# A change to a kernel

A Trainium2 kernel in Tile. Each change is traced through the code before it is run; then its result is given, and at the end why.

## The inputs

From the reference program:

~~~python
D_MODEL = 1024
BATCH = 1
SEQ = 512
DEPTH = 1
GRID_W = 64
CTX_LEN = 256
RMS_EPS = 1e-6
SSD_HEAD_DIM = 64
SSD_WIDTH = D_MODEL
SSD_HEADS = SSD_WIDTH // SSD_HEAD_DIM
SSD_GROUPS = 2
SSD_STATE = 128
SSD_CONV = 3
SSD_CHUNK = 128
SSD_XBC = SSD_WIDTH + 2 * SSD_GROUPS * SSD_STATE
POOL_WINDOWS = (2, 4, 8, 16)
POOL_WIDTH = D_MODEL // 2
POOL_GROUP_DIM = POOL_WIDTH // len(POOL_WINDOWS)
NA_HEAD_DIM = 64
NA_WIDTH = D_MODEL // 2
NA_HEADS = NA_WIDTH // NA_HEAD_DIM
NA_KH = 8
NA_KW = 16
MIX_WIDTH = SSD_WIDTH + POOL_WIDTH + NA_WIDTH
IN_WIDTH = SSD_WIDTH + SSD_XBC + 2 * SSD_HEADS + POOL_WIDTH + 3 * NA_WIDTH
PEER_HEADS = 8
PEER_NKEYS = 128
PEER_EXPERTS = PEER_NKEYS * PEER_NKEYS
PEER_QDIM = 256
PEER_TOPK = 16
PEER_BLOCK = 128
kernel_name = 'hybrid_ssd_pool_natten_peer_dit'
_drawn_inputs = setup_inputs
def setup_inputs(seed: int = 0) -> dict:
    key = jax.random.key(seed)
    ks = jax.random.split(key, 24)
    L, D = DEPTH, D_MODEL
    nrm = lambda k, shape, s: jax.random.normal(k, shape, jnp.float32) * s
    dt0 = jnp.exp(jax.random.uniform(ks[9], (L, 2, SSD_HEADS), jnp.float32, math.log(1e-3), math.log(1e-1)))
    dt_bias = dt0 + jnp.log(-jnp.expm1(-dt0))
    return {
        'x': nrm(ks[0], (BATCH, SEQ, D), 1.0),
        'c': nrm(ks[1], (BATCH, D), 1.0),
        'ctx': nrm(ks[2], (BATCH, CTX_LEN, D), 1.0),
        'c_ctx': nrm(ks[3], (D,), 0.5),
        'ada_w': nrm(ks[4], (L, D, 6 * D), 0.5 * D ** -0.5),
        'ada_b': nrm(ks[5], (L, 6 * D), 0.01),
        'norm1_g': 1.0 + nrm(ks[6], (L, D), 0.01),
        'w_in': nrm(ks[7], (L, D, IN_WIDTH), D ** -0.5),
        'conv_w': nrm(ks[8], (L, SSD_CONV, SSD_XBC), SSD_CONV ** -0.5),
        'conv_b': nrm(ks[10], (L, SSD_XBC), 0.01),
        'a_log': jnp.log(jax.random.uniform(ks[11], (L, 2, SSD_HEADS), jnp.float32, 1.0, 16.0)),
        'dt_bias': dt_bias,
        'd_skip': 1.0 + nrm(ks[12], (L, SSD_HEADS), 0.1),
        'ssd_norm_g': 1.0 + nrm(ks[13], (L, SSD_WIDTH), 0.01),
        'pool_w': nrm(ks[14], (L, len(POOL_WINDOWS), POOL_GROUP_DIM, POOL_GROUP_DIM), POOL_GROUP_DIM ** -0.5),
        'pool_scale': 1.0 + nrm(ks[15], (L, POOL_WIDTH), 0.1),
        'na_rpb': nrm(ks[16], (L, NA_HEADS, 2 * NA_KH - 1, 2 * NA_KW - 1), 0.02),
        'w_out': nrm(ks[17], (L, MIX_WIDTH, D), MIX_WIDTH ** -0.5),
        'norm2_g': 1.0 + nrm(ks[18], (L, D), 0.01),
        'peer_wq': nrm(ks[19], (L, D, PEER_HEADS * PEER_QDIM), D ** -0.5),
        'peer_keys': nrm(ks[20], (L, PEER_HEADS, 2, PEER_NKEYS, PEER_QDIM // 2), (PEER_QDIM // 2) ** -0.5),
        'peer_u': nrm(ks[21], (L, PEER_EXPERTS, D), D ** -0.5),
        'peer_v': nrm(ks[22], (L, PEER_EXPERTS, D), PEER_TOPK ** -0.5),
        'final_g': 1.0 + nrm(ks[23], (D,), 0.01),
    }
def setup_inputs(seed=0):
    import zlib
    import numpy as np
    out = dict(_drawn_inputs(seed))
    spreads = {}
    factors = {'ctx': 3.932,
     'c_ctx': 3.865,
     'ada_b': 5.026,
     'norm1_g': 8.0,
     'conv_b': 64.0,
     'd_skip': 47.216,
     'ssd_norm_g': 64.0,
     'pool_scale': 3.921,
     'na_rpb': 64.0,
     'norm2_g': 64.0,
     'final_g': 34.655}
    for name, (base, spread) in spreads.items():
        noise = np.random.default_rng([zlib.crc32(name.encode()), seed]).standard_normal(out[name].shape)
        drawn = base * np.exp(spread * noise) if base else spread * noise
        out[name] = __import__('jax').numpy.asarray(drawn.astype(out[name].dtype))
    for name, factor in factors.items():
        out[name] = (out[name] * factor).astype(out[name].dtype)
    return out
~~~

## The kernel

This version passes the check below. Parts that the changes do not touch are left out, as marked.

~~~python
import numpy as np
from contextlib import ExitStack
import concourse.bass as bass
import concourse.tile as tile
from concourse import mybir
F32 = mybir.dt.float32
F32R = mybir.dt.float32r
F16 = mybir.dt.float16
I32 = mybir.dt.int32
U32 = mybir.dt.uint32
AF = mybir.ActivationFunctionType
ALU = mybir.AluOpType
AX = mybir.AxisListType
PSUM = bass.MemoryType.PSUM
P = 128
D = 1024
KB = D // P
SEQ = 512
CTX = 256
NTOK = SEQ + CTX
NX = SEQ // P
NT = NTOK // P
NH = 16
# ... lines 24 to 35 left out
C_ID, C_U, C_L, C_SU, C_SL, C_ONE, C_SEL = 0, 128, 256, 384, 512, 640, 768
# ... lines 37 to 57 left out
def _poolcnt():
    t = np.arange(SEQ)
    out = np.zeros((4, SEQ), np.float32)
    for i, w in enumerate(WINDOWS):
# ... lines 62 to 64 left out
    return np.ascontiguousarray(np.broadcast_to(out.reshape(1, 4 * SEQ), (P, 4 * SEQ)))
def layout(i):
# ... lines 67 to 77 left out
    ab = np.zeros((P, 3, 512), np.float32)
    b = f["ada_b"][0].reshape(3, 4, 512)
    for j in range(4):
        ab[32 * j] = b[:, j]
        ab[32 * j + 1] = b[:, j]
    A["ada_b"] = ab[:, 1:].reshape(P, 2 * 512)
# ... lines 84 to 93 left out
    rows = np.concatenate([f["a_log"][0].reshape(32), f["dt_bias"][0].reshape(32), f["d_skip"][0]])
    A["rowv"] = np.broadcast_to(rows[None], (P, 80))
    A["rowg"] = np.broadcast_to(np.concatenate([f["norm2_g"][0], f["final_g"]])[None], (P, 2048))
# ... lines 97 to 106 left out
    for v, g in enumerate((0, 1, 3)):
        for ci in range(16):
            c = g * 16 + ci
            cs = min(max(c - 8, 0), 48)
            for kc in range(cs, cs + 16):
# ... lines 112 to 128 left out
def build(tc, A, out, dbg=None):
    nc = tc.nc
    V, S, G, PE = nc.vector, nc.scalar, nc.gpsimd, nc.tensor
# ... lines 132 to 135 left out
    class Pools:
        def __init__(self):
            self.st = ExitStack()
        def sb(self, name, bufs=1, side="left"):
            with tc.using_default_side(side):
                return self.st.enter_context(tc.tile_pool(name=name, bufs=bufs))
        def ps(self, name, bufs=1, side="left"):
            with tc.using_default_side(side):
                return self.st.enter_context(tc.tile_pool(name=name, bufs=bufs, space=PSUM))
        def close(self):
            self.st.close()
    def split(hi, lo, full, eng=None, lows=None):
        S.activation(hi, full, AF.Copy)
        def low():
            (eng or V).tensor_tensor(lo, full, hi.bitcast(F32), ALU.subtract)
        if lows is None:
# ... lines 152 to 154 left out
    def mm3(ps, ah, al, bh, bl, start, stop):
        PE.matmul(ps, ah, bh, start=start, stop=False)
        PE.matmul(ps, ah, bl, start=False, stop=False)
        PE.matmul(ps, al, bh, start=False, stop=stop)
    class Stream:
        def __init__(self):
            self.raw, self.spl, self.i, self.j = [], [], 0, 0
        def extend(self, pools, tag, nraw, nspl, side):
            if nraw:
                self.raw += [pools.sb("wraw" + tag, bufs=nraw, side=side)] * nraw
            if nspl:
                self.spl += [pools.sb("wspl" + tag, bufs=nspl, side=side)] * nspl
# ... lines 167 to 171 left out
            nc.sync.dma_start(raw if len(src.shape) == 2 else raw.rearrange("p (k c) -> p k c", k=src.shape[1]), src)
            return raw
        def split(self, raw, nk, eng=None, lows=None):
            ws = self.spl[self.j % len(self.spl)]
            self.j += 1
            h = ws.tile([P, 1024], F32R, name="wh")
            l = ws.tile([P, 1024], F32R, name="wl")
            split(h, l, raw, eng, lows)
            return h.rearrange("p (k c) -> p k c", k=nk), l.rearrange("p (k c) -> p k c", k=nk)
    def wstream(pools, tag, nraw, nspl, side):
        st = Stream()
        st.extend(pools, tag, nraw, nspl, side)
        return st.load, st.split
    def kpc(src):
        return src.rearrange("(k p) c -> p k c", p=P)
    root = Pools()
    pers = root.sb("pers")
    cc = pers.tile([P, KB, 32], F32, name="cc")
    nc.sync.dma_start(cc, A["cc"].rearrange("p (k c) -> p k c", k=KB))
    cst = pers.tile([P, NCST], F32, name="cst")
    nc.scalar.dma_start(cst[:, 0:P], A["cst"][:, 0:P])
    ident = cst[:, C_ID:C_ID + P]
    U_in, L_in = cst[:, C_U:C_U + P], cst[:, C_L:C_L + P]
    SU, SL, ONE = cst[:, C_SU:C_SU + P], cst[:, C_SL:C_SL + P], cst[:, C_ONE:C_ONE + P]
    colv = pers.tile([P, 92], F32, name="colv")
    rowv = pers.tile([P, 80], F32, name="rowv")
    n1g, n2g, sng = colv[:, 0:8], colv[:, 8:16], colv[:, 16:24]
    convw, convb, pscale = colv[:, 24:60], colv[:, 60:72], colv[:, 72:76]
    epsc = pers.tile([P, 1], F32, name="epsc")
    V.memset(epsc, EPS)
    mod = pers.tile([P, 2, 512], F32, name="mod")
    mod1T = pers.tile([P, KB, 2, 2], F32, name="mod1T")
    sc1T = pers.tile([P, KB, 2], F32, name="sc1T")
    sc2T = pers.tile([P, KB], F32, name="sc2T")
    sh2T = pers.tile([P, KB], F32, name="sh2T")
# ... lines 207 to 212 stand in the diff
    act_d = tc.dram_tile([len(AHEAD), P, TD], F32, name="act_d")
    def rstd_of(pool, ssq, n, width):
        std = pool.tile([P, n], F32, name="std")
        S.activation(std, ssq, AF.Sqrt, bias=epsc, scale=1.0 / width)
        r = pool.tile([P, n], F32, name="rstd")
        V.reciprocal(r, std)
        return r
    def rsqrt_of(pool, ssq, width):
        m = pool.tile([P, 1], F32, name="rqm")
        u = pool.tile([P, 1], F32, name="rqu")
        r = pool.tile([P, 1], F32, name="rqr")
        V.tensor_scalar(m, ssq, 1.0 / width, EPS, ALU.mult, ALU.add)
        V.tensor_scalar(u.bitcast(I32), m.bitcast(I32), 1, None, ALU.logical_shift_right)
        V.tensor_scalar(r.bitcast(I32), u.bitcast(I32), -1.0, float(0x5f3759df), ALU.mult, ALU.add)
        V.tensor_scalar(m, m, -0.5, None, ALU.mult)
        for _ in range(3):
            V.scalar_tensor_tensor(u, r, m, r, ALU.mult, ALU.mult)
            V.scalar_tensor_tensor(r, u, 1.5, r, ALU.add, ALU.mult)
        return r
    nap = Pools()
    na1 = nap.sb("na1")
    kT = na1.tile([P, 4, NTOK], F32, name="kT")
    qT = na1.tile([P, 4, SEQ], F32, name="qT")
    vc = na1.tile([P, 2, 512], F32, name="vc")
    ssdp = Pools()
    si = ssdp.sb("ssdin", side="right")
    xsn = si.tile([P, NT, D], F32, name="xsn")
    Bn = si.tile([P, NT, 256], F32, name="Bn")
    BT = si.tile([P, 2, 770], F32, name="BT")
    CT = si.tile([P, 2, SEQ], F32, name="CT")
    dtn = si.tile([P, 2, NT, NH], F32, name="dtn")
    an = si.tile([P, 2, NT, NH], F32, name="an")
    gp = Pools()
    up = gp.sb("uT")
# ... lines 247 to 249 left out
    ws.extend(gp, "G", 3, 2, "left")
    wload, wspl = ws.load, ws.split
    gps = Pools()
    psG = gps.ps("psG", bufs=6)
    psT = gps.ps("psT", bufs=2)
    ucp = Pools()
    upc = ucp.sb("uTc")
    uch = upc.tile([P, KB, CTX], F32R, name="uch")
    ucl = upc.tile([P, KB, CTX], F32R, name="ucl")
    ap_ = Pools()
    ws.extend(ap_, "A", 0, 1, "left")
    a1 = ap_.sb("a1")
# ... lines 262 to 268 left out
    for t in range(NT):
        src = A["x"][t * P:(t + 1) * P, :] if t < NX else A["ctx"][(t - NX) * P:(t - NX + 1) * P, :]
# ... lines 271 to 273 left out
    S.activation(a1.tile([P, 1], F32, name="warm"), epsc, AF.Sqrt)
# ... lines 275 to 279 left out
    def x_T(t):
        for q4 in range(2):
            pt = psT.tile([P, 4, P], F32, name="pt")
            for j in range(4):
                kb = q4 * 4 + j
                PE.transpose(pt[:, j, :], xin[t][:, kb * P:(kb + 1) * P], ident)
# ... lines 286 to 288 left out
            else:
                S.activation(dst, pt, AF.Copy)
    slots = [xsn[:, t, :] for t in range(NT)] + [ap.rearrange("p a b -> p (a b)")[:, 0:1024] for ap in (Bn, BT, CT)]
    a_todo = [(q, kp) for q in range(4) for kp in range(4)]
    a_raw, raws, spls = {}, {}, {}
    def a_load(n=1):
        for _ in range(n):
            if a_todo:
                q, kp = a_todo.pop(0)
# ... lines 298 to 303 left out
    def a_mm(q, kp):
        w = a_raw.pop((q, kp))
        for k2 in range(2):
            for i in range(2):
                j = 2 * k2 + i
                PE.matmul(aps[32 * j:32 * j + 32, q % 2 * 256:q % 2 * 256 + 256], cc[:, 2 * kp + k2, :], w[:, k2, i, :],
# ... lines 310 to 316 left out
    def a_mod(q):
# ... lines 318 to 320 left out
        for i in range(2):
            PE.transpose(pt[:, i, :], m[:, i * P:(i + 1) * P], ident)
# ... lines 323 to 325 left out
        bias = colv[:, 76:92].rearrange("p (k s) -> p k s", s=2)[:, ks].unsqueeze(3).broadcast_to([P, 2, 2, 2])
        V.tensor_tensor(mt, pv[:, 1], bias, ALU.add)
        V.tensor_tensor(mt, mt, pv[:, 0], ALU.add)
        V.scalar_tensor_tensor(sc1T[:, ks], mt[:, :, 1, :], 1.0, n1g[:, ks].unsqueeze(2).broadcast_to([P, 2, 2]), ALU.add, ALU.mult)
    ulow = {}
    def u_high(kb):
        uf = a1.tile([P, NTOK], F32, name="uf", bufs=2)
        for cond, cs in ((0, slice(0, SEQ)), (1, slice(SEQ, NTOK))):
            V.tensor_scalar(uf[:, cs], xT[:, kb, cs], sc1T[:, kb, cond:cond + 1], mod1T[:, kb, 0, cond:cond + 1], ALU.mult, ALU.add)
        ulow[kb] = []
        split(uh[:, kb, :], ul[:, kb, :], uf[:, :SEQ], G, ulow[kb])
        split(uch[:, kb, :], ucl[:, kb, :], uf[:, SEQ:], V, ulow[kb])
    def u_low(kb):
        for f in ulow.pop(kb):
            f()
    wlow = {}
    def w_split(cb):
        spls[cb] = wspl(raws.pop(cb), KB, None, wlow.setdefault(cb, []))
    def w_low(cb):
        wlow.pop(cb)[0]()
    def mm_xc(px, pc, h, l, k):
        s, e = k == 0, k == KB - 1
        PE.matmul(px, h[:, k, :], uh[:, k, :], start=s, stop=False)
        PE.matmul(pc, h[:, k, :], uch[:, k, :], start=s, stop=False)
        PE.matmul(px, h[:, k, :], ul[:, k, :], start=False, stop=False)
        PE.matmul(pc, h[:, k, :], ucl[:, k, :], start=False, stop=False)
        PE.matmul(px, l[:, k, :], uh[:, k, :], start=False, stop=e)
        PE.matmul(pc, l[:, k, :], uch[:, k, :], start=False, stop=e)
# ... lines 354 to 375 left out
    order.close()
    early = list(zip(pxs, pcs))
    for nm, ap in (("uh", uh), ("ul", ul), ("uch", uch), ("ucl", ucl)):
        dump(nm, ap.bitcast(F32))
    ws.keep(3, 2)
    ap_.close()
# ... lines 382 to 391 left out
    def projN(c0, nt):
        accs = [psG.tile([P, 512], F32, name="acc") for _ in range(nt)]
        for kk in range(4):
            h, l = wspl(wload(kpc(A["w_in"][kk * 256:(kk + 1) * 256, c0:c0 + 512])), 2)
            for t in range(nt):
                for k2 in range(2):
                    k = kk * 2 + k2
                    ah_, al_, tx = (uh, ul, t) if t < NX else (uch, ucl, t - NX)
# ... lines 400 to 402 left out
    adp = Pools()
    ad1 = adp.sb("ad1")
    def ada_bank(bank, pool):
        adab = pool.tile([P, 512], F32, name="adab")
        nc.scalar.dma_start(adab, A["ada_b"][:, (bank - 1) * 512:bank * 512])
        ps = psG.tile([P, 512], F32, name="acc")
        for k in range(KB):
            for jj in range(2):
                w = xin[(2 * k + jj) % NT]
                nc.sync.dma_start(w, A["ada_w"][k * P:(k + 1) * P, (bank - 1) * 2048 + jj * 1024:(bank - 1) * 2048 + (jj + 1) * 1024])
                for j2 in range(2):
                    j = jj * 2 + j2
                    PE.matmul(ps[32 * j:32 * j + 32, :], cc[:, k, :], w[:, j2 * 512:(j2 + 1) * 512],
# ... lines 416 to 420 left out
        for q in range(4):
            PE.transpose(pt[:, q, :], m[:, q * P:(q + 1) * P], ident)
        yield pt.rearrange("p m (j r) -> p j m r", r=32)
    def ada_rest():
        for r in ada_bank(1, ad1):
            if r is not None:
                V.tensor_copy(jm(sh2T), r[:, 2:4, :, 0])
            yield
        for r in ada_bank(2, ad1):
            if r is not None:
# ... lines 431 to 433 left out
    cvp = Pools()
    tp = cvp.sb("tmpC", bufs=2, side="right")
# ... lines 436 to 441 left out
    def dt_part():
        dtx = tp.tile([P, 2, NT, NH], F32, name="dtx", bufs=1)
# ... lines 444 to 448 left out
        def dir_bc(ap, n):
            return ap.rearrange("p (d h) -> p d h", d=2).unsqueeze(2).broadcast_to([P, 2, n, NH])
        pds = (psG.tile([P, 512], F32, name="acc")[0:64, :], psG.tile([P, 512], F32, name="acc")[0:64, 0:CTX])
        for k in range(KB):
            for hl in range(2):
                for pd, us in zip(pds, ((uh, ul), (uch, ucl))):
                    PE.matmul(pd, whl[:, k], us[hl][:, k, :], start=k + hl == 0, stop=k == KB - 1 and hl == 1)
        dts = tp.tile([64, NTOK], F32, name="dts", bufs=1)
        S.activation(dts[:, :SEQ], pds[0], AF.Copy)
        S.activation(dts[:, SEQ:], pds[1], AF.Copy)
        yield
        pt = psT.tile([P, 4, P], F32, name="pt").rearrange("p a b -> p (a b)")
        for t in range(NT):
            PE.transpose(pt[:, t * 64:(t + 1) * 64], dts[:, t * P:(t + 1) * P], ident[0:64, 0:64])
# ... lines 463 to 466 left out
        t1, t2, t3 = (tp.tile([P, 2 * NT * NH], F32, name=nm, bufs=1) for nm in ("sp1", "sp2", "sp3"))
        V.scalar_tensor_tensor(t1, sx, -1.0, sx, ALU.mult, ALU.max)
        S.activation(t1, t1, AF.Exp, scale=-1.0)
        V.tensor_scalar(t2, t1, 2.0, None, ALU.add)
        V.reciprocal(t2, t2)
        V.tensor_tensor(t1, t1, t2, ALU.mult)
        V.tensor_tensor(t2, t1, t1, ALU.mult)
        V.tensor_scalar(t3, t2, 2.0 / 17, None, ALU.mult)
        for n in (15, 13, 11, 9, 7, 5, 3):
            V.scalar_tensor_tensor(t3, t3, 2.0 / n, t2, ALU.add, ALU.mult)
        V.scalar_tensor_tensor(t3, t3, 2.0, t1, ALU.add, ALU.mult)
        V.scalar_tensor_tensor(dtn.rearrange("p d t h -> p (d t h)"), sx, 0.0, t3, ALU.max, ALU.add)
        ah = tp.tile([P, 32], F32, name="ah", bufs=1)
        S.activation(ah, rowv[:, 0:32], AF.Exp)
        V.tensor_scalar(ah, ah, -1.0, None, ALU.mult)
        V.tensor_tensor(an, dtn, dir_bc(ah, NT), ALU.mult)
        dump("dtn", dtn)
    dtp = dt_part()
    for cb in range(12):
# ... lines 486 to 490 left out
        S.activation(xp[:, 1:513], px, AF.Copy)
        S.activation(xp[:, 515:771], pc[:, :CTX], AF.Copy)
# ... lines 493 to 503 left out
        for j in range(4):
            PE.transpose(pt[:, j, :], sT[:, j * P:(j + 1) * P], ident)
        V.tensor_copy(dst[:, 0:4, :], pt)
        pt = psT.tile([P, 4, P], F32, name="pt")
        for j in range(2):
            PE.transpose(pt[:, j, :], sT[:, 514 + j * P:514 + (j + 1) * P], ident)
        S.activation(dst[:, 4:6, :], pt[:, 0:2, :], AF.Copy)
# ... lines 511 to 513 left out
    cvp.close()
    plp = Pools()
    pl1 = plp.sb("pl1", side="right")
    pl2 = plp.sb("pl2", bufs=3, side="right")
# ... lines 518 to 521 left out
    def pool_out(b, src, dst):
        pp = psG.tile([P, 512], F32, name="acc")
        PE.matmul(pp, pw[:, b, :], src[:, 8:520], start=True, stop=True)
        S.activation(dst[:, 8:520], pp, AF.Copy, scale=pscale[:, b:b + 1])
        nc.scalar.dma_start(mix_d[8 + b], dst[:, 8:520])
    for b in range(4):
        pcnt = pl2.tile([P, SEQ], F32, name="pcnt")
        nc.scalar.dma_start(pcnt, A["pcnt"][:, b * SEQ:(b + 1) * SEQ])
        px, _ = projT(A["w_in"][:, PL0 + b * P:PL0 + (b + 1) * P], False)
        next(ada, None)
        pl = pl2.tile([P, LP], F32, name="pl")
        G.memset(pl[:, 0:8], 0.0)
        G.memset(pl[:, 520:528], 0.0)
        S.activation(pl[:, 8:520], px, AF.Copy)
        a, bb = pl2.tile([P, LP], F32, name="pa"), pl2.tile([P, LP], F32, name="pb")
        G.tensor_tensor(a[:, 1:528], pl[:, 0:527], pl[:, 1:528], ALU.add)
        cur, nxt = a, bb
        for w in WINDOWS[1:b + 1]:
            d, lo = w // 4, w // 2
            G.tensor_tensor(nxt[:, lo:LP - lo], cur[:, lo - d:LP - lo - d], cur[:, lo + d:LP - lo + d], ALU.add)
            cur, nxt = nxt, cur
        G.tensor_tensor(nxt[:, 8:520], cur[:, 8:520], pcnt, ALU.mult)
        G.tensor_tensor(nxt[:, 8:520], nxt[:, 8:520], pl[:, 8:520], ALU.subtract)
        pend.append((b, nxt, cur))
        if len(pend) > 2:
            pool_out(*pend.pop(0))
    for b in range(4):
        px, pc = projT(A["w_in"][:, K0 + b * P:K0 + (b + 1) * P])
        S.activation(kT[:, b, :SEQ], px, AF.Copy)
        S.activation(kT[:, b, SEQ:], pc[:, :CTX], AF.Copy)
        next(ada, None)
        if pend:
            pool_out(*pend.pop(0))
    for t, acc in enumerate(projN(V0, NT)):
        if t < NX:
            vt = ad1.tile([P, 512], F32, name="vt", bufs=3)
            V.tensor_copy(vt, acc)
            nc.scalar.dma_start(v_d[t * P:(t + 1) * P, :], vt)
        else:
            V.tensor_copy(vc[:, t - NX, :], acc)
    plp.close()
# ... lines 563 to 570 stand in the diff
    m1 = mp.sb("m1", side="right")
    m2 = mp.sb("m2", bufs=2, side="right")
    psM = mp.ps("psM", bufs=2)
    psY = mp.ps("psY", bufs=1)
    gps = Pools()
    psG = gps.ps("psG2", bufs=4, side="right")
    order = ExitStack()
    order.enter_context(tc.manual_schedule())
    plan = {}
    def at(step, f, *a):
        plan.setdefault(step, []).append((f, a))
    def before(step, f, *a):
        plan.setdefault(step, []).insert(0, (f, a))
    def run(step):
        for f, a in plan.pop(step, ()):
            f(*a)
    pieces = [(kpc(A["w_in"][kk * 256:(kk + 1) * 256, half * 512:(half + 1) * 512]), 2) for half in range(2) for kk in range(4)]
    pieces += [(kpc(A["w_in"][:, Q0 + b * P:Q0 + (b + 1) * P]), KB) for b in range(4)]
    raws, spls, zacc = {}, {}, {}
    def p_load(i):
        if i < len(pieces):
            raws[i] = wload(pieces[i][0])
    def p_split(i):
# ... lines 594 to 600 stand in the diff
        h, l = spls[half * 4 + kk]
        if kk == 0:
            zacc[t] = psG.tile([P, 512], F32, name="acc")
        for k2 in range(2):
            k = kk * 2 + k2
            mm3(zacc[t], uh[:, k, t * P:(t + 1) * P], ul[:, k, t * P:(t + 1) * P], h[:, k2, :], l[:, k2, :],
                k == 0, k == KB - 1)
    def q_out(b):
        V.tensor_scalar(qT[:, b, :].rearrange("p (g r c) -> p r g c", g=4, c=16),
                        zacc.pop(b).rearrange("p (r g c) -> p r g c", g=4, c=16), HD ** -0.5, None, ALU.mult)
    def q_mm(b, part):
        h, l = spls[8 + b]
        if part == 0:
            zacc[b] = psG.tile([P, 512], F32, name="acc")
        for k in (2 * part, 2 * part + 1):
            mm3(zacc[b], h[:, k, :], l[:, k, :], uh[:, k, :], ul[:, k, :], k == 0, k == KB - 1)
    p_load(0)
    p_load(1)
    p_split(0)
    for g in range(4):
        at(2 + g, nc.sync.dma_start, vw_d[g], v_d.rearrange("(r c) d -> r c d", c=64)[:, KCOL[g]:KCOL[g] + 32, :])
    for i in range(12):
        at(4 * i, p_load, i + 2)
        at(4 * i + 1, p_split, i + 1)
        for t in range(4):
            if i < 8:
                at(4 * i + t, z_mm, i // 4, i % 4, t)
                if i % 4 == 3:
                    at(4 * i + t + 1, z_out, i // 4, t)
            else:
                at(4 * i + t, q_mm, i - 8, t)
        if i >= 8:
            at(4 * i + 4, q_out, i - 8)
    FILLED = 48
# ... lines 635 to 649 stand in the diff
        return ap.unsqueeze(2).broadcast_to([P, ap.shape[1], HD])
    def hv(ap):
        return ap.rearrange("p (h q) -> p h q", q=HD)
    def hb(ap):
        return ap.unsqueeze(2).broadcast_to([P, 4, P])
    def mb(ap):
        return ap.unsqueeze(1).broadcast_to([P, 4, P])
    def half_of(g):
        return slice(g * 512, (g + 1) * 512), slice(g * 8, (g + 1) * 8)
    SB = m1.tile([P, 4, D], F32, name="SB")
    st, tmp = {}, {}
    def st_in(i, c, w, g):
        gs, hs = half_of(g)
        tmp[i, g] = m2.tile([P, 512], F32, name="xd", bufs=1)
        V.tensor_tensor(hv(tmp[i, g]), hv(xsn[:, c, gs]), hbc(w[:, c, hs]), ALU.mult)
    def st_mm(i, prev, c, to, nxt, g):
        gs, hs = half_of(g)
        if g == 0:
            st[nxt] = SB[:, nxt[1], :] if nxt[0] == "b" else m2.tile([P, D], F32, name="sfw")
        ps = psM.tile([P, 512], F32, name="mm")
        PE.matmul(ps, Bn[:, c, g * P:(g + 1) * P], tmp[i, g], start=True, stop=True)
        if prev is not None:
            V.tensor_tensor(hv(st[nxt][:, gs]), hv(st[prev][:, gs]), hbc(to[:, c, hs]), ALU.mult)
        tmp[i, g] = ps
    def st_add(i, prev, nxt, g):
        gs, hs = half_of(g)
        ps = tmp.pop((i, g))
        if prev is None:
            S.activation(st[nxt][:, gs], ps, AF.Copy)
        else:
            V.tensor_tensor(st[nxt][:, gs], st[nxt][:, gs], ps, ALU.add)
    def st_plan(i, step, prev, c, w, to, nxt, g):
        at(step, st_in, i, c, w, g)
        at(step + 1, st_mm, i, prev, c, to, nxt, g)
        at(step + 2, st_add, i, prev, nxt, g)
    seq = [(None, 5, enB, toB, "B"), ("B", 4, enB, toB, ("b", 3)), (None, 4, enF, toF, "F"), ("F", 5, enF, toF, ("f", 0)),
           (("b", 3), 3, enB, toB, ("b", 2)), (("b", 2), 2, enB, toB, ("b", 1)), (("b", 1), 1, enB, toB, ("b", 0))]
    for i, (prev, c, w, to, nxt) in enumerate(seq):
        for g in range(2):
            st_plan(i, 1 + 2 * (2 * i + g), prev, c, w, to, nxt, g)
    cbm, ys, yds, zts, un, offp, fin = {}, {}, {}, {}, {}, {}, {}
    def c_mm(c):
        ct = slice(c * P, (c + 1) * P)
        cbm[c] = psM.tile([P, 512], F32, name="mm")
        for g in range(2):
            PE.matmul(cbm[c][:, g * P:(g + 1) * P], BT[:, g, ct], CT[:, g, ct], start=True, stop=True)
    def c_mask(c):
        ps = cbm.pop(c)
        for g in range(2):
# ... lines 699 to 726 stand in the diff
        ee, t1 = un[c, u]
        V.tensor_tensor(t1, t1, ee, ALU.mult)
    def u_diag(c, u):
        g, t1 = u // 2, un.pop((c, u))[1]
        if u % 2 == 0:
            yds[c, g] = psY.tile([P, 512], F32, name="yd")
        for j in range(4):
            h = u * 4 + j
            PE.matmul(yds[c, g][:, (h % 8) * HD:(h % 8 + 1) * HD], t1[:, j, :], xsn[:, c, h * HD:(h + 1) * HD],
                      start=True, stop=True)
    def y_init(c):
        ys[c] = m2.tile([P, D], F32, name="y")
        G.tensor_tensor(hv(ys[c]), hv(xsn[:, c, :]), hbc(rowv[:, 64:80]), ALU.mult)
    def o_mm(c, g, d):
        gs, hs = half_of(g)
        offp[c, g, d] = psM.tile([P, 512], F32, name="mm")
        PE.matmul(offp[c, g, d], CT[:, g, c * P:(c + 1) * P], st[d, c][:, gs], start=True, stop=True)
    def o_add(c, g, d):
        gs, hs = half_of(g)
        yt = m2.tile([P, 512], F32, name="ytmp", bufs=1)
        V.tensor_tensor(hv(yt), hv(offp.pop((c, g, d))), hbc((inF if d == "f" else inB)[:, c, hs]), ALU.mult)
        G.tensor_tensor(ys[c][:, gs], ys[c][:, gs], yt, ALU.add)
    def y_add(c, g):
        gs, hs = half_of(g)
        V.tensor_tensor(ys[c][:, gs], ys[c][:, gs], yds.pop((c, g)), ALU.add)
    def f_load(c):
        for g in range(2):
            zts[c, g] = m2.tile([P, 512], F32, name="ztl")
            nc.sync.dma_start(zts[c, g], zs_d[c * P:(c + 1) * P, g * 512:(g + 1) * 512])
    def f_gate(c):
        if "yraw" in dbg:
            nc.sync.dma_start(dbg["yraw"][c * P:(c + 1) * P, :], ys[c])
        for g in range(2):
            gs, hs = half_of(g)
            G.tensor_tensor(ys[c][:, gs], ys[c][:, gs], zts[c, g], ALU.mult)
    def f_square(c):
        fin[c] = m2.tile([P, 2], F32, name="ysq")
        for g in range(2):
            gs, hs = half_of(g)
            S.activation(zts.pop((c, g)), ys[c][:, gs], AF.Square, accum_out=fin[c][:, g:g + 1])
    def f_norm(c):
        sq = fin[c]
        V.tensor_tensor(sq[:, 0:1], sq[:, 0:1], sq[:, 1:2], ALU.add)
        rs = rsqrt_of(m2, sq[:, 0:1], D)
        V.tensor_scalar(ys[c], ys[c], rs, None, ALU.mult)
    def f_T(c, q4):
        pt = fin["ps"].tile([P, 4, P], F32, name="pt")
        for j in range(4):
            b = q4 * 4 + j
            PE.transpose(pt[:, j, :], ys[c][:, b * P:(b + 1) * P], ident)
        fin[c, q4] = pt
    def f_out(c, q4):
        ft = m2.tile([P, 4, P], F32, name="ft", bufs=1)
        b4 = slice(q4 * 4, q4 * 4 + 4)
        V.tensor_tensor(ft, fin[c, q4], sng[:, b4].unsqueeze(2).broadcast_to([P, 4, P]), ALU.mult)
        fin[c, q4] = ft
# ... lines 783 to 789 stand in the diff
        at(b - 2, c_mm, c)
        at(b - 1, c_mask, c)
# ... lines 792 to 799 stand in the diff
            at(b + 2 + 2 * i, o_mm, c, g, d)
            at(b + 3 + 2 * i, o_add, c, g, d)
        if c < 3:
            st_plan(10 + c, b + 3, ("f", c), c, enF, toF, ("f", c + 1), 0)
            st_plan(10 + c, b + 6, ("f", c), c, enF, toF, ("f", c + 1), 1)
        at(b + 7, y_add, c, 0)
        at(b + 11, y_add, c, 1)
        at(b + 8, f_load, c)
        at(b + 12, f_gate, c)
        at(b + 13, f_square, c)
        at(b + 14, f_norm, c)
        for q4 in range(2):
            at(b + FT[c] + q4, f_T, c, q4)
            at(b + FT[c] + q4 + 1, f_out, c, q4)
            at(b + FT[c] + q4 + 2, f_store, c, q4)
    SCANNED = B0 + 3 * PER + FT[3] + SX
# ... lines 816 to 822 stand in the diff
    na2 = natp.sb("na2")
    nat = natp.sb("na3", bufs=3)
    psS = natp.ps("psS", bufs=2, side="right")
    psP = natp.ps("psP", bufs=1, side="right")
    psFp = Pools()
    fin["ps"] = psFp.ps("psF", bufs=1, side="right")
    mixN = na2.tile([P, 4, SEQ], F32, name="mixN")
    vls = {}
    units = [(hp, g, hh) for hp in range(4) for g in range(4) for hh in range(2)]
    au, pos_ = {}, {}
    def a_load(n):
        if n < 32:
            hp, g, hh = units[n]
            au[n] = nat.tile([P, 256], F32, name="nb", bufs=4)
            nc.sync.dma_start(au[n], A["nabias"][hp * 2 + hh, KVAR[g]])
        if n < 4:
            vls[n] = na2.tile([P, 2, 512], F32, name=f"vl{n}")
            nc.sync.dma_start(vls[n], vw_d[n].rearrange("(f r) c d -> (r c) f d", f=2))
    def a_scores(n):
        hp, g, hh = units[n]
        hr = slice(64 * hh, 64 * hh + 64)
        sps = psS.tile([P, 512], F32, name="sps")
        lq = qT[hr, hp, g * P:(g + 1) * P]
        PE.matmul(sps[:, 0:256], lq,
                  kT[hr, hp, :SEQ].rearrange("p (r c) -> p r c", c=64)[:, :, KCOL[g]:KCOL[g] + 32],
                  start=True, stop=True)
        PE.matmul(sps[:, 256:512], lq, kT[hr, hp, SEQ:], start=True, stop=True)
        au[n] = (au[n], sps)
    def a_exp(n):
        nb, sps = au[n]
        pr = nat.tile([P, 512], F32, name="pr")
        mx = nat.tile([P, 4], F32, name="mx")
        V.tensor_tensor_reduce(pr[:, 0:256], sps[:, 0:256], nb, 1.0, NEG, ALU.add, ALU.max, mx[:, 0:1])
        V.tensor_reduce(mx[:, 1:2], sps[:, 256:512], AX.X, ALU.max)
        V.tensor_scalar(mx[:, 2:3], mx[:, 0:1], mx[:, 1:2], -1.0, ALU.max, ALU.mult)
        sm = nat.tile([P, 4], F32, name="sm")
        S.activation(pr[:, 0:256], pr[:, 0:256], AF.Exp, bias=mx[:, 2:3], accum_out=sm[:, 0:1])
        S.activation(pr[:, 256:512], sps[:, 256:512], AF.Exp, bias=mx[:, 2:3], accum_out=sm[:, 1:2])
# ... lines 861 to 867 left out
    def a_T(n):
        pr = au[n]
        pt = psT.tile([P, 4, P], F32, name="pt")
        for j in range(4):
            PE.transpose(pt[:, j, :], pr[:, j * P:(j + 1) * P], ident)
        au[n] = pt
    def a_copy(n):
        pT = nat.tile([P, 4, P], F32, name="pT")
        S.activation(pT, au[n], AF.Copy)
        au[n] = pT
    def a_values(n):
        hp, g, hh = units[n]
        h, pT, vl = hp * 2 + hh, au.pop(n), vls[g]
# ... lines 881 to 883 left out
        for j in range(4):
            vv = vl[:, j, h * 64:(h + 1) * 64] if j < 2 else vc[:, j - 2, h * 64:(h + 1) * 64]
            PE.matmul(po[64 * hh:64 * hh + 64, :], vv, pT[:, j, :], start=j == 0, stop=j == 3)
    def a_out(n):
        hp, g, hh = units[n]
        S.activation(mixN[:, hp, :].rearrange("p (r c) -> p r c", c=64)[:, :, g * 16:(g + 1) * 16],
                     pos_[0].rearrange("p (r c) -> p r c", c=16), AF.Copy)
# ... lines 891 to 893 left out
    for n in range(32):
        a0 = A0 + 2 * n
        at(a0 - 4 if n >= 2 else A0, a_load, n)
        at(a0, a_scores, n)
        at(a0 + 1, a_exp, n)
        for of, fn in zip(AOFF, (a_norm, a_T, a_copy, a_values)):
            at(a0 + of, fn, n)
        if n % 2:
            at(a0 + AOFF[4], a_out, n)
    for step in range(A0, SCANNED + 1):
        run(step)
    psFp.close()
    mp.close()
    ssdp.close()
    wop = Pools()
# ... lines 909 to 911 left out
    op = Pools()
    o1 = op.sb("o1", side="right")
# ... lines 914 to 918 left out
    h = o1.tile([P, NX, D], F32, name="h")
    def row_bc(dst, ps_of, bank, j0):
        for j in range(2):
            ps = ps_of()
            PE.matmul(ps, cst[:, C_SEL + (j0 + j) * P:C_SEL + (j0 + j + 1) * P], mod[:, bank - 1, :],
                      start=True, stop=True)
            S.activation(dst[:, j * 512:(j + 1) * 512], ps, AF.Copy)
# ... lines 926 to 942 left out
    def i_high(i):
        kind, n = items[i]
        raw = raws.pop(i)
# ... lines 946 to 953 left out
    def i_low(i):
        lows.pop(0)()
        i_load(i + 4)
    accs = [psO.tile([P, 512], F32, name="acc") for _ in range(NX)]
# ... lines 958 to 960 left out
    for i in range(12):
        before(O0 + 4 + 2 * i + IH, i_high, i)
        at(O0 + 4 + 2 * i + IL, i_low, i)
    at(O0 + 4, row_bc, g1r, lambda: psS.tile([P, 512], F32, name="sps"), 1, 0)
    for j, kk in enumerate((4, 5, 0, 1, 2, 3)):
        for t in range(NX):
            at(O0 + 10 + 4 * j + t + (6 if j >= 2 else 0),
# ... lines 968 to 971 left out
    order.close()
    order = ExitStack()
    order.enter_context(tc.manual_schedule(engines={mybir.EngineType.PE}))
# ... lines 975 to 982 left out
    natp.close()
    nap.close()
    rp = Pools()
    r1 = rp.sb("r1")
# ... lines 987 to 994 left out
    o2p = Pools()
    o2 = o2p.sb("o2", side="right")
    psT3 = o2p.ps("psT3", bufs=1, side="right")
    ssq = o2.tile([P, NX, 2], F32, name="ssq2")
    for t in range(NX):
# ... lines 1000 to 1004 left out
    def out_end(t, half, acc):
        hs = slice(half * 512, (half + 1) * 512)
        tmp = o2.tile([P, 512], F32, name="otmp", bufs=2)
        V.tensor_tensor(tmp, acc, g1r[:, hs], ALU.mult)
        (G if half == 0 else V).tensor_tensor(h[:, t, hs], h[:, t, hs], tmp, ALU.add)
        S.activation(tmp, h[:, t, hs], AF.Square, accum_out=ssq[:, t, half:half + 1])
    for kk in (6, 7):
        w = out_w(kk, 0)
        for t in range(NX):
# ... lines 1014 to 1016 left out
    accs = [psO.tile([P, 512], F32, name="acc") for _ in range(NX)]
    for i, kk in enumerate((4, 5, 0, 1, 2)):
        w = out_w(kk, 1)
        if i == 2:
            row_bc(bcr, psu, 2, 0)
            row_bc(bcr2, psu, 1, 2)
            G.tensor_tensor(bcr, bcr, n2row, ALU.mult)
            G.tensor_tensor(bcr, bcr, n2row, ALU.add)
        for t in range(NX):
# ... lines 1026 to 1030 left out
    def e_split(a, i, eng=None):
        sp[a, i] = wspl(ld[a, i], (KB, 2)[i], eng)
    last = [(kk, out_w(kk, 1)) for kk in (3, 6, 7)]
    S.activation(o2.tile([P, 1], F32, name="warm"), epsc, AF.Sqrt)
    order.close()
# ... lines 1036 to 1041 left out
    def h_add(t):
        G.tensor_tensor(h[:, t, 512:], h[:, t, 512:], xns[t][:, 0:512], ALU.add)
# ... lines 1044 to 1050 left out
    def norm2_T(t):
        xn = xns.pop(t)
        for q4 in range(2):
            pts[q4] = (psT, psT3)[q4].tile([P, 4, P], F32, name="pt")
            for j in range(4):
                PE.transpose(pts[q4][:, j, :], xn[:, (q4 * 4 + j) * P:(q4 * 4 + j + 1) * P], ident)
        if t == 3:
            G.tensor_tensor(u2G, xn, bcr, ALU.mult)
# ... lines 1059 to 1067 left out
    def norm2_split(t, q4):
        ks, ts_ = slice(q4 * 4, q4 * 4 + 4), slice(t * P, (t + 1) * P)
        split(u2h[:, ks, ts_], u2l[:, ks, ts_], ufs[q4], V if q4 or t == 3 else G)
    e_fetch(AHEAD[0], 0)
    e_fetch(AHEAD[1], 0)
    e_split(AHEAD[0], 0, G)
    for t in range(NX):
# ... lines 1075 to 1092 left out
    def ahead_steps(depth):
        n = len(AHEAD)
        pieces = [(a, 0) for a in AHEAD] + FIRST
        for i in range(2, n):
            for m in range(i, len(pieces) if depth() else i + 1):
                if m <= i + 2 * depth() and pieces[m] not in ld:
                    e_fetch(*pieces[m])
                if m <= i + depth() and pieces[m] not in sp:
                    e_split(*pieces[m], G if m < n else V)
# ... lines 1102 to 1121 left out
    G.tensor_tensor(u2G, u2G, bcr2, ALU.add)
# ... lines 1123 to 1129 left out
    order.close()
    o2p.close()
    op.close()
    psp.close()
    wxp = Pools()
    wp = Pools()
    u1 = wp.sb("u1", bufs=2, side="right")
    tw = wp.sb("tw", side="right")
    gt = wp.sb("gt", bufs=4, side="right")
    tkps = Pools()
    psT = tkps.ps("psT4", bufs=1)
    tkp = Pools()
    tk = tkp.sb("tk1", side="right")
    scp = Pools()
    sc1 = scp.sb("sc1", side="right")
    sc2 = scp.sb("sc2", bufs=2, side="right")
# ... lines 1146 to 1148 left out
    for cd in cds:
        G.memset(cd, NEG)
    vv_ = [sc1.tile([P, 8, 2, 16], F32, name=f"v{t}") for t in range(NX)]
    ix_ = [tk.tile([P, 8, 2, 16], U32, name=f"ix{t}") for t in range(NX)]
# ... lines 1153 to 1163 left out
    ts_a = [tk.tile([P, 8, 16], F32, name=f"ts{t}") for t in range(NX)]
    pos_a = [tk.tile([P, 8, 16], U32, name=f"pos{t}") for t in range(NX)]
    def scores(hi, pq):
# ... lines 1167 to 1169 left out
        S.activation(qk, pq, AF.Copy)
        ps = psO.tile([P, 512], F32, name="acc")
        for t in range(NX):
            PE.matmul(ps[:, t * P:(t + 1) * P], qk[:, t * P:(t + 1) * P], keys, start=True, stop=True)
        sc = sc1.tile([P, NX, P], F32, name="sc", bufs=3)
        S.activation(sc, ps.rearrange("p (t k) -> p t k", t=NX), AF.Copy)
# ... lines 1176 to 1178 left out
        for t in range(NX):
# ... lines 1180 to 1182 left out
    def top_pairs(t, hh):
        cd = cds[t % 2]
        v1, v2 = vv_[t][:, hh, 0, :], vv_[t][:, hh, 1, :]
        V.tensor_tensor(cd[:, 0:48].rearrange("p (j n) -> p j n", n=16)[:, :, 0:5],
                        v2[:, 0:5].unsqueeze(1).broadcast_to([P, 3, 5]),
                        v1[:, 0:3].unsqueeze(2).broadcast_to([P, 3, 5]), ALU.add)
        V.tensor_scalar(cd[:, 5:16], v2[:, 5:16], v1[:, 0:1], None, ALU.add)
        V.tensor_scalar(cd[:, 21:24], v2[:, 5:8], v1[:, 1:2], None, ALU.add)
        V.tensor_tensor(cd[:, 48:128].rearrange("p (j n) -> p j n", n=16)[:, :, 0:2],
                        v2[:, 0:2].unsqueeze(1).broadcast_to([P, 5, 2]),
                        v1[:, 3:8].unsqueeze(2).broadcast_to([P, 5, 2]), ALU.add)
# ... lines 1194 to 1199 left out
    order.enter_context(tc.manual_schedule(engines={mybir.EngineType.PE, mybir.EngineType.Pool}))
    pend = None
    wq, wqs = {0: wq0}, {}
    for hi in range(16):
# ... lines 1204 to 1210 left out
        if hi < 15:
            wqs[hi + 1] = wspl(wq[hi + 1], KB, G if hi else V)
        hh_, ll_ = wqs.pop(hi)
# ... lines 1214 to 1216 left out
        if pend is not None:
# ... lines 1218 to 1221 left out
        if hi == 2:
            G.iota(iota16, pattern=[[1, 16], [0, P]], base=0, channel_multiplier=0, allow_small_or_imprecise_dtypes=True)
            G.iota(iotaA, pattern=[[1, P], [0, 8]], base=0, channel_multiplier=0, allow_small_or_imprecise_dtypes=True)
# ... lines 1225 to 1228 left out
    scp.close()
    order.close()
# ... lines 1231 to 1233 left out
    rtp = Pools()
    tk2 = rtp.sb("tk2", bufs=2, side="right")
    slots = {}
    def route(t):
# ... lines 1238 to 1240 left out
        V.tensor_tensor(e, ts, ts[:, :, 0:1].broadcast_to([P, 8, 16]), ALU.subtract)
        S.activation(e, e, AF.Exp)
# ... lines 1243 to 1245 left out
        V.tensor_tensor(g.rearrange("p k h -> p h k"), e, es.unsqueeze(2).broadcast_to([P, 8, 16]), ALU.mult)
# ... lines 1247 to 1259 left out
        for i, jj in ((0, j1), (1, j2)):
# ... lines 1261 to 1263 left out
            V.tensor_tensor(eq, iota16, jj.rearrange("p k h -> p (k h)").unsqueeze(1).broadcast_to([P, 16, P]), ALU.is_equal)
            eqv = eq.rearrange("p j (k h) -> p j k h", h=8)
            V.tensor_tensor(eqv, eqv, it.unsqueeze(2).broadcast_to([P, 16, 16, 8]), ALU.mult)
# ... lines 1267 to 1274 left out
        if "idx" in dbg:
            for nm, ap in (("i1", res[0]), ("i2", res[1]), ("g", g)):
                nc.sync.dma_start(dbg["idx"][nm][t * P:(t + 1) * P, :], ap)
        slots[t] = (res[0], res[1], g)
# ... lines 1279 to 1282 left out
    rows = {}
    def g_load(k):
        if k < P:
            rows[k] = gt.tile([P, 2 * D], F32, name="row")
            G.indirect_dma_start(out=rows[k], out_offset=None, in_=A["peer_uv"],
                                 in_offset=bass.IndirectOffsetOnAxis(ap=idxG[:, k:k + 1], axis=0))
    def g_dot(k):
        row = rows[k]
# ... lines 1291 to 1295 left out
    def g_acc(k):
        row = rows.pop(k)
        S.activation(row[:, D:2 * D], row[:, D:2 * D], AF.Copy, scale=wG[:, k:k + 1])
        if k:
            G.tensor_tensor(accG, accG, row[:, D:2 * D], ALU.add)
        else:
            G.tensor_copy(accG, row[:, D:2 * D])
    def slots_T(t):
        pt = psT.tile([P, 4, P], F32, name="pt")
        for j, s in enumerate(slots[t]):
            PE.transpose(pt[:, j, :], s, ident)
        ts_ = slice(t * P, (t + 1) * P)
        S.activation(i1T[:, ts_], pt[:, 0, :], AF.Copy)
        S.activation(i2T[:, ts_], pt[:, 1, :], AF.Copy)
        S.activation(ghT[:, ts_], pt[:, 2, :], AF.Copy, scale=GSCALE)
        V.scalar_tensor_tensor(glT[:, ts_], pt[:, 2, :], GSCALE, ghT[:, ts_], ALU.mult, ALU.subtract)
    gq = {}
    def weights_T(t):
        for q8 in range(16):
# ... lines 1315 to 1317 left out
            def tb(ap):
                return ap[:, ts_].unsqueeze(1).broadcast_to([P, P, 8])
# ... lines 1320 to 1327 left out
            for q4 in range(2):
                ps = psD.tile([P, 4, P], F32, name="gdps")
                for j in range(4):
                    tt = q4 * 4 + j
                    PE.matmul(ps[:, j, :], ob[:, :, tt], oh[:, :, tt], start=True, stop=False)
                    PE.matmul(ps[:, j, :], ob[:, :, tt], ol[:, :, tt], start=False, stop=True)
                t0 = q8 % 4 * 8 + q4 * 4
                S.activation(stg[:, :, t0:t0 + 4].rearrange("p a t -> p t a"), ps, AF.Copy, scale=1.0 / GSCALE)
# ... lines 1336 to 1376 left out
    rtp.close()
    tkp.close()
    sgp = Pools()
    sg = sgp.sb("sg", bufs=2, side="right")
    gdp = Pools()
    gs2 = gdp.sb("gd2", bufs=2, side="right")
# ... lines 1383 to 1388 left out
    order.close()
    gdp.close()
    tkps.close()
    ep = Pools()
    esp = Pools()
    ex = esp.sb("ex", bufs=2)
    glp = Pools()
    gl = glp.sb("gl", bufs=3)
# ... lines 1397 to 1414 left out
    def e_weights(a):
        if a % 4 == 0:
# ... lines 1417 to 1419 left out
            if n < NQ:
                G.tensor_copy(gd[:, n, :], gq[0][:, 0:4, :].rearrange("p a t -> p (a t)"))
# ... lines 1422 to 1430 left out
    def e_w(a):
        x = ac.pop(a)
        xq = x.rearrange("p (q t) -> p q t", q=NQ)
        V.tensor_tensor(xq, xq, gw.pop(a), ALU.mult)
# ... lines 1435 to 1449 left out
    def f_mul(t, hf):
# ... lines 1451 to 1454 left out
        hs = slice(hf * 512, (hf + 1) * 512)
        src = accT[t][hf] if t < 3 else accG[:, hs]
        if "peer" in dbg:
            V.tensor_copy(sq[:, hs], src)
            nc.sync.dma_start(dbg["peer"][t * P:(t + 1) * P, hs], sq[:, hs])
        V.tensor_tensor(sq[:, hs], src, g2r[:, hs], ALU.mult)
        (V if t == 2 else G).tensor_tensor(hx[:, t, hs], sq[:, hs], hx[:, t, hs], ALU.add)
    def f_sq(t, hf):
        hs = slice(hf * 512, (hf + 1) * 512)
        S.activation(sqs[t][:, hs], hx[:, t, hs], AF.Square, accum_out=fss[t][:, hf:hf + 1])
# ... lines 1465 to 1467 left out
    def f_gain(t, hf):
        hs = slice(hf * 512, (hf + 1) * 512)
        (V if t == 2 else G).tensor_tensor(sqs[t][:, D + hf * 512:D + hf * 512 + 512], hx[:, t, hs], fgr[:, hs], ALU.mult)
    def f_norm(t):
        r = f_rstd(t)
        y = sqs[t][:, D:2 * D]
        if t in (1, 2):
            S.activation(y[:, 0:512], y[:, 0:512], AF.Copy, scale=r)
            V.tensor_scalar(y[:, 512:], y[:, 512:], r, None, ALU.mult)
            for hf in range(2):
                hs = slice(hf * 512, (hf + 1) * 512)
                nc.sync.dma_start(out[t * P:(t + 1) * P, hs], y[:, hs])
        else:
            S.activation(y, y, AF.Copy, scale=r)
# ... lines 1482 to 1487 left out
    with tc.manual_schedule():
        e_weights(0)
        sgp.close()
        gls.append(glp.sb("gl2"))
        e1 = ep.sb("e1", side="right")
        g2r = e1.tile([P, D], F32, name="g2r")
        fgr = e1.tile([P, D], F32, name="fgr")
        hx = e1.tile([P, NX, D], F32, name="hx")
# ... lines 1496 to 1553 left out
    glp.close()
    esp.close()
    ep.close()
    wp.close()
    wop.close()
    wxp.close()
    rp.close()
    root.close()
# ... lines 1562 to 1572 left out
~~~

## The check

Each version is built for the chip and then run in the instruction-level simulator with its race detector on. The run must end, and the outputs must be finite and agree with the reference within bounds. A version can fail by a data race, a semaphore race, a deadlock, NaN or inf, wrong values, a read of memory that it has not written, or a refusal by the build. The simulator fills memory that was never written with NaN and refuses most reads of bytes that still belong to an earlier tile. Tile gives a tile its slot at its first write; tiles of one tag take their slots in the order in which the code first writes them, while other ready work may be reordered; a deadlock over slots is found when the kernel is built.

## Change 1, to the kernel above

~~~diff
--- before.py
+++ after.py
@@ -207,6 +207,7 @@
     zs_d = tc.dram_tile([SEQ, D], F32, name="zs_d")
     v_d = tc.dram_tile([SEQ, 512], F32, name="v_d")
     vw_d = tc.dram_tile([4, 8, 32, 512], F32, name="vw_d")
+    cs_d = tc.dram_tile([2, NX, NH, P], F32, name="cs_d")
     mix_d = tc.dram_tile([16, P, SEQ], F32, name="mix_d")
     h_d = tc.dram_tile([SEQ, D], F32, name="h_d")
     gd_d = tc.dram_tile([NQ, P, P, TQ], F32, name="gd_d")
@@ -563,8 +564,6 @@
     adp.close()
     ucp.close()
     gps.close()
-    fz = Pools()
-    fl = fz.sb("fl", bufs=2)
     psp = Pools()
     psT = psp.ps("psT1", bufs=1)
     mp = Pools()
@@ -594,7 +593,7 @@
         if i < len(pieces):
             spls[i] = wspl(raws.pop(i), pieces[i][1])
     def z_out(half, t):
-        zt = fl.tile([P, 512], F32, name="zt")
+        zt = m2.tile([P, 512], F32, name="ztl")
         S.activation(zt, zacc.pop(t), AF.Silu)
         nc.scalar.dma_start(zs_d[t * P:(t + 1) * P, half * 512:(half + 1) * 512], zt)
     def z_mm(half, kk, t):
@@ -635,15 +634,23 @@
     af = an[:, 0].rearrange("p t h -> p (t h)")
     ab = an[:, 1].rearrange("p t h -> p (t h)")
     HC = NT * NH
-    def decay(mask, mov, nm):
+    cs = m1.tile([P, 2, NX, NH], F32, name="cs")
+    def decay(mask, mov, nm, d=None):
         ps = psM.tile([P, 512], F32, name="mm")
         PE.matmul(ps[:, :HC], mask, mov, start=True, stop=True)
+        if d is not None:
+            V.tensor_copy(cs[:, d].rearrange("p t h -> p (t h)"), ps[:, :NX * NH])
         d = m1.tile([P, NT, NH], F32, name=nm)
         S.activation(d.rearrange("p t h -> p (t h)"), ps[:, :HC], AF.Exp)
         return d
     enF, enB = decay(SU, af, "enF"), decay(SL, ab, "enB")
     toF, toB = decay(ONE, af, "toF"), decay(ONE, ab, "toB")
-    inF, inB = decay(U_in, af, "inF"), decay(L_in, ab, "inB")
+    inF, inB = decay(U_in, af, "inF", 0), decay(L_in, ab, "inB", 1)
+    ps = psM.tile([P, 512], F32, name="mm")
+    PE.transpose(ps[:, 0:P], cs.rearrange("p d t h -> p (d t h)"), ident)
+    csT = m1.tile([P, P], F32, name="csT")
+    S.activation(csT, ps[:, 0:P], AF.Copy)
+    nc.sync.dma_start(cs_d.rearrange("d c h t -> (d c h) t"), csT)
     V.tensor_tensor(enB, enB, dtn[:, 1], ALU.mult)
     V.tensor_tensor(enF, enF, dtn[:, 0], ALU.mult)
     def hbc(ap):
@@ -699,28 +706,27 @@
             for nm, msk in (("U", U_in), ("L", L_in)):
                 cbm[g, nm] = m2.tile([P, P], F32, name=f"cb{nm}{g}", bufs=1)
                 V.tensor_tensor(cbm[g, nm], ps[:, g * P:(g + 1) * P], msk, ALU.mult)
+    def u_load(c, u):
+        un[c, u] = m2.tile([P, 2, 4, P], F32, name="csr")
+        nc.sync.dma_start(un[c, u], cs_d[:, c, u * 4:u * 4 + 4, :].unsqueeze(0).broadcast_to([P, 2, 4, P]))
     def u_in(c, u):
         g, hs = u // 2, slice(u * 4, u * 4 + 4)
-        mf = m2.tile([P, 4, P], F32, name="mf", bufs=1)
-        G.tensor_tensor(mf, mb(U_in), hb(an[:, 0, c, hs]), ALU.mult)
-        mbk = m2.tile([P, 4, P], F32, name="mbk", bufs=1)
-        G.tensor_tensor(mbk, mb(L_in), hb(an[:, 1, c, hs]), ALU.mult)
+        rows = un.pop((c, u))
+        for d, eng in enumerate((G, V)):
+            for j in range(4):
+                i = u * 4 + j
+                eng.tensor_scalar(rows[:, d, j, :], rows[:, d, j, :], cs[:, d, c, i:i + 1], cs[:, d, c, i:i + 1], ALU.min, ALU.subtract)
         t1 = m2.tile([P, 4, P], F32, name="t1", bufs=3)
         t2 = m2.tile([P, 4, P], F32, name="t2")
         for j in range(4):
             S.activation(t1[:, j, :], cbm[g, "U"], AF.Copy, scale=dtn[:, 0, c, u * 4 + j:u * 4 + j + 1])
         G.tensor_tensor(t2, mb(cbm[g, "L"]), hb(dtn[:, 1, c, hs]), ALU.mult)
-        un[c, u] = [mf, mbk, t1, t2]
-    def u_mm(c, u):
-        mf, mbk, t1, t2 = un[c, u]
-        ps = psM.tile([P, 512], F32, name="mm")
-        PE.matmul(ps, SU, mf.rearrange("p a b -> p (a b)"), start=True, stop=False)
-        PE.matmul(ps, SL, mbk.rearrange("p a b -> p (a b)"), start=False, stop=True)
-        un[c, u] = [ps, t1, t2]
+        un[c, u] = [rows, t1, t2]
     def u_exp(c, u):
-        ps, t1, t2 = un[c, u]
+        rows, t1, t2 = un[c, u]
+        V.tensor_tensor(rows[:, 0], rows[:, 0], rows[:, 1], ALU.add)
         ee = m2.tile([P, 4, P], F32, name="ee", bufs=1)
-        S.activation(ee.rearrange("p a b -> p (a b)"), ps, AF.Exp)
+        S.activation(ee, rows[:, 0], AF.Exp)
         V.tensor_tensor(t1, t1, t2, ALU.add)
         un[c, u] = [ee, t1]
     def u_mul(c, u):
@@ -783,7 +789,7 @@
     def f_store(c, q4):
         nc.sync.dma_start(mix_d[q4 * 4:q4 * 4 + 4, :, c * P:(c + 1) * P].rearrange("b p t -> p b t"), fin.pop((c, q4)))
     fin["ps"] = psT
-    B0, PER = 28, 8
+    B0, PER, LD = 28, 8, 2
     FT, SX = (15, 15, 15, 15), 4
     for c in range(4):
         b = B0 + PER * c
@@ -792,8 +798,8 @@
         for u in range(4):
             at(b + 2 * u + 4, u_diag, c, u)
             at(b + 2 * u, u_in, c, u)
-            at(b + 2 * u + 1, u_mm, c, u)
-            at(b + 2 * u + 2, u_exp, c, u)
+            at(b + 2 * u - LD, u_load, c, u)
+            at(b + 2 * u + 1, u_exp, c, u)
             at(b + 2 * u + 3, u_mul, c, u)
         at(b + 1, y_init, c)
         for i, (g, d) in enumerate(((0, "f"), (0, "b"), (1, "f"), (1, "b"))):
@@ -816,7 +822,6 @@
     for step in range(FILLED + 1):
         run(step)
     dump("mod", mod)
-    fz.close()
     gp.close()
     gps.close()
     natp = Pools()
~~~

### Trace

1. The diff, hunk by hunk.
 - New DRAM tile `cs_d` [2, 4, 16, 128].
 - Pool `fz`/`fl` is removed, at creation and close.
 - `z_out` takes its tile from `m2`, tag `ztl` (2 slots, [P,512]), which `f_load` also uses.
 - `decay` gains `d`. `cs` [P,2,4,16] and `csT` [P,128] join `m1`; one more `mm` bank is used for a transpose; one DMA writes `cs_d`.
 - `u_load` is new, with tag `csr` (2 slots, [P,2,4,P]). `u_in` does in-place min/subtract on G and V. `u_mm`, `mf` and `mbk` go. `u_exp` adds on V and reads SBUF.
 - `LD = 2`. `u_load` runs at b+2u-2, and `u_exp` moves from b+2u+2 to b+2u+1.

2. Does the formula equal the removed one? The old matmuls gave the sum over p of SU[p,m]·U_in[p,i]·a[p], plus the mirrored SL/L_in term. Taking the masks as their names say, the first is the sum over m < p <= i, and zero for i <= m. `decay(U_in, af, "inF", 0)` leaves the inclusive prefix sum C[m] on partition m. The new term is min(C[i], C[m]) - C[m]. `an` is `dtn` times `ah`, and `ah` is -exp(a_log), so a <= 0 and C does not increase. For i > m the minimum is C[i]; for i <= m it is C[m] and the term is 0. Backward, the suffix sum is most negative at small i: i < m gives C[i]-C[m], and i >= m gives 0. `V.tensor_tensor(rows[:, 0], rows[:, 0], rows[:, 1], ALU.add)` joins both halves as the PSUM accumulation did. The algebra closes.

3. Indices. `ps[:, :NX * NH]` is 64 of 96 columns, the first four chunks in (t h) order, and `cs[:, d]` is 4·16 = 64. The parameter `d` is used before `d = m1.tile(...)` rebinds it. `cs` flattened is 128 columns, so the transpose is 128x128 and row (d t h) of `csT` holds time along its columns. `"d c h t -> (d c h) t"` has the same order and 128 rows. For c=0,u=0 the load reads heads 0..3 of chunk 0; for c=2,u=1 heads 4..7; for c=3,u=3 heads 12..15. The scalar index is `i = u * 4 + j`, last 15, in bounds, matching row j. No mismatch.

4. Operand legality. The transpose reads SBUF and writes PSUM in fp32. V copies PSUM to SBUF, S does likewise, and the DMA reads SBUF `csT`. G touches only `rows` and `cs`, both SBUF, so the ban on GpSimd in PSUM is kept. Both pointer scalars of one instruction are [P,1] fp32 (the same operand), meeting the same-dtype rule of the Trainium skill's page "VectorE: DVE Perf Modes". Output and input overlap exactly, so a split half is not read after being overwritten by the other port. The broadcast is on the DMA source; the destination names each element once, with 128 partitions outermost. Legal.

5. Who writes before the first read? `cs` halves 0 and 1 are written by the two `V.tensor_copy` calls before `PE.transpose`. `cs_d` is written before the steps run, and the first `u_load` is at 28-2 = 26. Tile tracks the DRAM tile, and therefore the semaphore between the two sync DMAs. The Trainium skill's DMA page says queue order alone would not order them; Tile's dependency supplies the wait. Likewise V and S both read the `inF` bank, and Tile serializes any same-bank pair of engines. G writes `rows[:, 0]` and V writes `rows[:, 1]`; V's add reads both and waits for G. Closed.

6. `csr` slots. `u_load` of (0,0) is at 26, (0,1) at 28, (0,2) at 30. The third needs the slot of (0,0), whose last reader `u_exp` is at 29. Middle: (1,2) loads at 38 and needs the slot of (1,0), exp at 37. Crossing: (1,0) loads at 34 and needs (0,2), exp at 28+4+1 = 33. Last: (3,3) loads at 56 and needs (3,1), exp at 55. Every release lies in an earlier step. The dictionary also holds: `un[c, u]` is set by load, popped by `u_in` two steps later, set again, read at +1 and +3, popped at +4.

7. `ee` has one slot and `u_exp` moved. `u_exp(0,1)` is at 28+2+1 = 31; `u_mul(0,0)` is also at 31. Does exp precede mul? `at` appends, and iteration u=0 adds its mul before iteration u=1 adds its exp, so mul runs first. Across chunks, `u_mul(0,3)` at 37 is appended before `u_exp(1,0)` at 37. No cycle. For `t1` (3 slots), `u_diag(u-2)` is appended before `u_in(u)` of the same step. `t2` is now freed earlier.

8. `mm`, two slots. With `u_mm` gone, take chunk 0. Step 34 has `o_mm` i=2 and `c_mm(1)`. Step 35 runs `o_add` i=2, then `st_mm`, then `c_mask(1)`: the `st_mm` slot comes from the `o_add` before it. Step 36 has `o_mm` i=3 taking the slot `c_mask` freed. In the setup, the transpose waits for V copies that wait only for earlier matmuls, and S and V release the banks. No hang.

9. `ztl` sharing. `z_out` runs at 13..16 and 29..32; `f_load(0)` is at 36, after the stores were issued. `f_load(1)` is at 44, after `f_square(0)` at 41. On the sync queue, `a_load(n)` needs the `nb` slot of n-4, whose reader `a_exp` is three steps earlier, so it cannot strand a later `u_load`. `m2` exists before any `z_out` runs. Closed.

10. Space during the fill, bytes per partition.
 - `pers`: 11232, with `cst` taken as 1280 columns from the printed selectors.
 - `na1`: 12288+8192+4096 = 24576.
 - `ssdin`: 24576+6144+6176+4096+768+768 = 42528.
 - `uh`, `ul` as two [P,8,512] tiles: 32768. Stream G: 12288+16384 = 28672.
 - `m1`: 16384+2304+512+512 = 19712.
 - `m2`: xd 2048, sfw 8192, cb 2048, csr 8192, t1 6144, t2 4096, ee 2048, y 8192, ytmp 2048, ztl 4096, ysq 64, rq 192, ft 2048 = 49408.
 
 Total 208896 against about 208 KiB, leaving about 3,900. The former version is 207872 on the same count: +8192 and +1024, -4096 for `mf`/`mbk`, -4096 for `fl`, net +1024. Lines 24-35 and 247-249 are left out, so a small doubt stays. After `gp` closes, 147456 plus 24576 plus about 16.7 KB is well below.

11. Numerics. The new form subtracts two long sums where the old one summed only the interval. With `norm1_g` near 8, projection spread is about 8, dt averages a few, and A reaches 16, so |C| may reach several thousand, where an fp32 ulp is about 5e-4. Does this produce inf or a large error? The minimum caps every exponent at 0, so exp <= 1 and no overflow. The diagonal is C[m]-C[m]; transpose, copies and DMA carry the same fp32 value, so it is 0. Off-diagonal weights err by roughly 1e-3 at worst, and only in the late rows (forward) or early rows (backward) of fast-decaying heads. The routing downstream could amplify this; the bound is not printed. This stays a risk, not a finding.

12. Weighing. No fault is established. Riskiest new access is the broadcast read of `cs_d` into a reused `csr` slot; it closes by Tile's tracking of `cs_d` and by `at(b + 2 * u + 1, u_exp, c, u)` preceding the reuse. Remaining doubts are cancellation in the prefix sums first, then the space margin of about 4 KiB. The forecast is that the version passes.

Verdict before the run: it passes the check (chance of passing: 80 in 100).

### Result

The version passed the check.

## Why change 1 passed

A near version deadlocked:

~~~text
DeadlockException: Deadlock detected!
Tile csr_2926 (needed by I-2927, InstDMACopy from kernel.py::711) is waiting for a slot of tag 'csr' (without tag= or offset=, a tile's tag is its name) of pool 'm2' (bufs=2); all of that tag's slots are held by csr_2800, csr_2856.
Tile ft_3009 (needed by I-3010, InstTensorTensor from kernel.py::787) is waiting for a slot of tag 'ft' (without tag= or offset=, a tile's tag is its name) of pool 'm2' (bufs=1); all of that tag's slots are held by ft_2966.
If the tiles on a line above must be live at the same time, raise bufs= for their tag or give some of them another tag.
  line 1574, in kernel: with tile.TileContext(nc) as tc:
~~~

From that version to this one:

~~~diff
--- before.py
+++ after.py
@@ -725,7 +725,7 @@
     def u_exp(c, u):
         rows, t1, t2 = un[c, u]
-        ee = rows[:, 0]
-        V.tensor_tensor(ee, ee, rows[:, 1], ALU.add)
-        S.activation(ee, ee, AF.Exp)
+        V.tensor_tensor(rows[:, 0], rows[:, 0], rows[:, 1], ALU.add)
+        ee = m2.tile([P, 4, P], F32, name="ee", bufs=1)
+        S.activation(ee, rows[:, 0], AF.Exp)
         V.tensor_tensor(t1, t1, t2, ALU.add)
         un[c, u] = [ee, t1]
@@ -790,5 +790,5 @@
         nc.sync.dma_start(mix_d[q4 * 4:q4 * 4 + 4, :, c * P:(c + 1) * P].rearrange("b p t -> p b t"), fin.pop((c, q4)))
     fin["ps"] = psT
-    B0, PER = 28, 8
+    B0, PER, LD = 28, 8, 2
     FT, SX = (15, 15, 15, 15), 4
     for c in range(4):
@@ -799,5 +799,5 @@
             at(b + 2 * u + 4, u_diag, c, u)
             at(b + 2 * u, u_in, c, u)
-            at(b + 2 * u - 4, u_load, c, u)
+            at(b + 2 * u - LD, u_load, c, u)
             at(b + 2 * u + 1, u_exp, c, u)
             at(b + 2 * u + 3, u_mul, c, u)
~~~

The fragile place is the `csr` slot handed from one `u_load` to the next on the sync queue, which `f_store` also uses. The passing version closes it with `LD` = 2 and `u_exp` at `b + 2 * u + 1`: each load is emitted one step after the last reader of the slot it reuses.

In the near version `ee = rows[:, 0]` kept the rows live until `u_mul` at b+2u+3, and loads ran at b+2u-4. Load (2,1) came at step 42 but needed the slot of (1,3), whose `u_mul` is at 45. There `f_out(0,1)`, appended by chunk 0, stands earlier on Vector. It needs the single `ft` slot, which `f_store(0,0)` frees from the sync queue, behind the blocked load. The message names both waits. It does not name the chunks; load (2,1), with `csr_2800` and `csr_2856` as (1,3) and (2,0), is likely, since `csr_2926` precedes `ft_2966` of step 44.

Now that load is at 44 and `u_exp(1,3)` at 43. By the printed schedule either edit alone would still close a cycle (not run). With -4, load (2,2) at 44 waits for step 45. With the alias, load (2,1) at 44 waits for `u_mul(1,3)` at 45. The rule comes from the code's order and the message.

The trace in hindsight. Step 6 decided it: "Every release lies in an earlier step" holds at 30/29, 34/33, 38/37 and 56/55, recounted. 

The gap is that `f_store` and the single `ft` slot were never traced. Step 9 looked at the sync queue only for `a_load`. Step 6's fact closes that cycle as well, without saying so.

Step 10 rested partly on left-out lines. Step 11 guessed the size of dt and of the prefix sums. The pass settles space in the build and the cancellation for the tested inputs, and nothing about the chip.

To carry over. When a prefetch DMA is added to a fixed schedule, check that the last reader of the slot it reuses is emitted before it. Otherwise, check whether that reader's engine first waits for a store queued behind the load.
